# A change to a kernel

A Trainium2 kernel in raw Bass. Each change is traced through the code before it is run; then its result is given, and at the end why.

## The inputs

From the reference program:

~~~python
D_MODEL = 1024
BATCH = 1
SEQ = 512
DEPTH = 2
MLA_HEADS = 8
MLA_Q_LORA = 256
MLA_KV_LORA = 128
MLA_NOPE = 64
MLA_ROPE = 32
MLA_V = 64
DIFF_HEADS = 8
DIFF_HEAD_DIM = 32
DIFF_ROT = DIFF_HEAD_DIM // 4
DIFF_QK = DIFF_HEADS * 2 * DIFF_HEAD_DIM
DIFF_V = DIFF_HEADS * 2 * DIFF_HEAD_DIM
SSM_GROUP = 16
SSM_GROUPS = 32
SSM_WIDTH = SSM_GROUP * SSM_GROUPS
SSM_STATE = 64
N_BRANCH = 3
IN_WIDTH = MLA_Q_LORA + MLA_KV_LORA + MLA_ROPE + 2 * DIFF_QK + DIFF_V + SSM_WIDTH + N_BRANCH * D_MODEL
ROPE_THETA = 500000.0
Q_BLOCK = 128
N_EXPERTS = 32
N_GROUPS = 8
EXPERTS_PER_GROUP = N_EXPERTS // N_GROUPS
TOP_K = 2
EXPERT_FF = 512
MOE_BLOCK = 128
DN_ALPHA = (2 * DEPTH) ** 0.25
DN_BETA = (8 * DEPTH) ** -0.25
LN_EPS = 1e-5
RMS_EPS = 1e-6
kernel_name = "hybrid_mla_diff_s5_moe_deepnorm"
~~~

The reference program's inputs, by name, type and shape:

~~~text
x: float32 [1, 512, 1024]
positions: int32 [1, 512]
w_in: float32 [2, 1024, 5536]
b_gate: float32 [2, 3, 1024]
mla_q_norm: float32 [2, 256]
mla_w_uq: float32 [2, 256, 768]
mla_kv_norm: float32 [2, 128]
mla_w_ukv: float32 [2, 128, 1024]
mla_w_out: float32 [2, 512, 1024]
diff_lambda: float32 [2, 4, 32]
diff_subln: float32 [2, 64]
diff_w_out: float32 [2, 512, 1024]
ssm_a_re: float32 [2, 32, 64]
ssm_a_im: float32 [2, 32, 64]
ssm_log_dt: float32 [2, 32]
ssm_b_re: float32 [2, 32, 64, 16]
ssm_b_im: float32 [2, 32, 64, 16]
ssm_c_re: float32 [2, 32, 16, 64]
ssm_c_im: float32 [2, 32, 16, 64]
ssm_d: float32 [2, 512]
ssm_w_glu: float32 [2, 512, 2048]
w_o: float32 [2, 1024, 1024]
ln_gain: float32 [2, 2, 1024]
ln_bias: float32 [2, 2, 1024]
router_w: float32 [1024, 32]
router_bias: float32 [32]
moe_w_gate: float32 [2, 32, 1024, 512]
moe_w_up: float32 [2, 32, 1024, 512]
moe_w_down: float32 [2, 32, 512, 1024]
~~~

## The kernel

This version passes the check below. Parts that the changes do not touch are left out, as marked.

~~~python
import math
from contextlib import ExitStack
import numpy as np
import concourse.bass as bass
from concourse import mybir
F32 = mybir.dt.float32
I32 = mybir.dt.int32
U32 = mybir.dt.uint32
ALU = mybir.AluOpType
ACT = mybir.ActivationFunctionType
AXX = mybir.AxisListType.X
P = 128
BANK = 512
DEPTH = 2
SEQ = 512
# ... lines 16 to 26 left out
SSM_W, GROUP, GROUPS, STATES = 512, 16, 32, 64
OFF_GATE = OFF_SSM + SSM_W
STILES = GROUPS * STATES // P
FINE = 32
COARSE = SEQ // FINE
DOUBLINGS = 10
# ... lines 33 to 42 left out
FAR = 4096.0
ROUND = 12582912.0
TWO_PI = 2 * math.pi
# ... lines 46 to 53 left out
for _k, _w in CONST_W.items():
# ... lines 55 to 77 left out
    return c
def layer_table():
    li = np.array([0.8 - 0.6 * math.exp(-0.3 * l) for l in range(DEPTH)])
# ... lines 81 to 94 stand in the diff
    y_ready=(0, 1, 0, 0, 0, 0), g_used=(0, 4, 0, 0, 0, 0),
    gate_room=(2, 8, 0, 0, 0, 0),
    merged_ready=(0, 0, 0, 12, 0, 0),
    ln_var=(0, 0, 0, 0, 4, 4), ln_root=(0, 0, 0, 0, 4, 4), ln_ready=(0, 0, 0, 0, 4, 4),
)
for _b in range(7):
    RAISED[f"full{_b}"] = RAISED[f"b{_b}"]
    RAISED[f"free{_b}"] = RAISED[f"b{_b}"]
RAISED["free7"] = RAISED["b7"]
def at(name, phase, n, step=0):
    v = n
    for k, (ph, steps) in enumerate(STEPS.items()):
# ... lines 107 to 113 stand in the diff
    return b, {4: BASE4, 5: BASE5, 6: BASE6}[b][hh] + u
class Chain:
    def __init__(self, eng, sem):
        self.eng, self.sem, self.n = eng, sem, 0
    def reset(self):
        self.eng.sem_clear(self.sem)
        self.n = 0
    def add(self, ins):
        ins.then_inc(self.sem, 1)
        self.n += 1
        return ins
    def wait(self):
        if self.n:
            self.eng.wait_ge(self.sem, self.n)
    def then(self, ins):
        self.add(ins)
        self.wait()
def build(nc, t_in, consts, layer_consts, out):
    ctx = ExitStack()
    sb = ctx.enter_context(nc.sbuf_tensor("sb", [P, 53100], F32))
    psum = ctx.enter_context(nc.psum_tensor("psum", [P, 8, BANK], F32))
# ... lines 135 to 158 left out
    def const(name):
        return cst[:, CONST_AT[name]:CONST_AT[name] + CONST_W[name]]
    ident, ones = const("ident"), const("ones")
    xT = kept.take(KD, SEQ)
    uT = kept.take(4, SEQ)
# ... lines 164 to 186 left out
    a_re, a_im, dt_, inv_a = (a1.take(STILES) for _ in range(4))
    radius, phi = a1.take(STILES), a1.take(STILES)
    bbar = a1.take(2, STILES, GROUP)
    c_nat = a1.take(2, 4, STATES)
# ... lines 191 to 203 left out
    sm = a2.take(16, STILES)
# ... lines 205 to 208 left out
    q_h, k_h, v_h = a3.take(TT, 96), a3.take(TT, 96), a3.take(TT, 64)
# ... lines 210 to 212 left out
    p1, p2, pT = (a3.take(P * TT * (TT + 1) // 2) for _ in range(3))
# ... lines 214 to 223 left out
    pads = Area(x_at + 2048, x_at + 4096).take(4, 512)
    bT, cT = a3.take(2, 512), a3.take(2, 4, 32)
    rot = a3.take(2, 2, SEQ)
    rtm = a3.take(2, SEQ)
    bu = a3.take(2, 2, SEQ)
# ... lines 229 to 266 left out
    def sem(name):
        sems[name] = ctx.enter_context(nc.semaphore(name))
        return sems[name]
    setup_in = sem("setup_in")
    setup_ang = sem("setup_ang")
    setup_trig = sem("setup_trig")
    setup_zero = sem("setup_zero")
    layer_first = sem("layer_first").num
    full = [sem(f"full{b}") for b in range(8)]
    free = [sem(f"free{b}") for b in range(8)]
    L = {n: sem(n) for n in RAISED if n[0:4] not in ("full", "free") and not (n[0] == "b" and n[1:].isdigit())}
    small_in, wssm_in, wmla_in, wuq_in = sem("small_in"), sem("wssm_in"), sem("wmla_in"), sem("wuq_in")
    wd_in = [sem(f"wd_in{i}") for i in range(2)]
    x_saved, wo_in, x_back, ln_in, ln2_in, y_in_s = (sem(n) for n in ("x_saved", "wo_in", "x_back", "ln_in", "ln2_in", "y_in_s"))
# ... lines 281 to 288 stand in the diff
    pass_first = sem("pass_first").num
    STAGES = ("idx", "x0", "x1", "gate", "up", "h", "y0", "y1")
    efull = {b: sem(f"efull_{b}") for b in STAGES}
    efree = {b: sem(f"efree_{b}") for b in STAGES}
    ebank = {b: k for k, b in enumerate(STAGES)}
    sel_ready, he_ready, silu_ready, rows_ready = sem("sel_ready"), sem("he_ready"), sem("silu_ready"), sem("rows_ready")
    eg_in, eu_in, ed_in = ([sem(f"{n}_in{i}") for i in range(2)] for n in ("eg", "eu", "ed"))
    pass_last = sem("pass_last").num
    gathered = [sem(f"gathered{i}") for i in range(2)]
    scattered = [sem(f"scattered{i}") for i in range(2)]
    arr = {n: sem(f"arrive_{n}") for n in ("layer", "moe", "pass", "passed", "end")}
    go = {n: sem(f"go_{n}") for n in ("layer", "moe", "pass", "passed", "end")}
    tick = sem("tick")
    chains = {n: sem(f"chain_{n}") for n in ("pe", "act", "dve", "pool")}
    out_done = sem("out_done")
# ... lines 304 to 307 left out
    def host(sp, name, clears, start=True):
# ... lines 309 to 314 left out
    def claim(pe, b, phase, u, step=0):
        v = at(f"free{b}", phase, u, step)
        if not (isinstance(v, int) and v == 0):
            pe.wait_ge(free[b], v)
    def filled(eng, b, phase, u, step=0):
        eng.wait_ge(full[b], at(f"full{b}", phase, u + 1, step))
    def emptied(eng, b, phase, u, step=0):
        eng.wait_ge(free[b], at(f"free{b}", phase, u + 1, step))
# ... lines 323 to 327 left out
    S3 = lambda v, *shape: v.to_broadcast(list(shape))
# ... lines 329 to 331 left out
    def _(sp):
# ... lines 333 to 338 left out
        with sp.Fori(0, DEPTH) as l:
# ... lines 340 to 358 left out
            for dst, src in loads:
                sp.dma_start(dst, src).then_inc(small_in, 16)
# ... lines 361 to 368 left out
            def load_gate(b):
                sp.dma_start(gw, rows(wl[:, bass.ds(b * GATE_W + OFF_GATE, GATE_W)])).then_inc(gw_in, 16)
                sp.dma_start(gb[0:1, :], b_gate_flat[bass.ds(l, 1), bass.ds(b * GATE_W, GATE_W)]).then_inc(gw_in, 16)
            def serve_heads(c, par, last):
                sp.wait_ge(wd_in[par], 48 * (c // 2 + 1))
                sp.sem_inc(L["wd_ready"], 1)
                for hh in range(2):
                    for t in range(TT):
                        b, u = gate_at(hh, t)
                        emptied(sp, b, "heads", u, c)
                        sp.dma_start(gates_d[t * P:(t + 1) * P, bass.ds(c * 2 * GATE_W + hh * GATE_W, GATE_W)], gout[:, t % 2, :]).then_inc(gates_saved, 16)
                        if hh == 1 and t == 0 and not last:
                            load_diff(c + 2, par)
                        if t == TT - 1 and not (last and par == 1 and hh == 1):
                            load_gate(2 * c + hh + 1)
                        sp.wait_ge(gates_saved, c * 128 + 16 * (4 * hh + t + 1))
# ... lines 385 to 391 stand in the diff
                sp.sem_inc(L["gate_room"], 1)
            for c in range(4):
                serve_heads(c, c % 2, c >= 2)
            def load_branch(i, n):
                w2 = [rows(t_in["mla_w_out"][l]), rows(t_in["diff_w_out"][l]), rows(t_in["ssm_w_glu"][l])][i]
                if n:
                    filled(sp, 3, "merge", 2 * i + 1, 0)
# ... lines 399 to 401 left out
            sp.wait_ge(L["gelu_done"], at("gelu_done", "join", 1))
# ... lines 403 to 462 left out
    def _(pe):
        ch = Chain(pe, chains["pe"])
        pe.wait_ge(setup_in, 80)
        with pe.Fori(0, DEPTH) as l:
            meet(pe, "layer")
            def transpose_x(phase, u):
                for k in range(KD):
# ... lines 470 to 472 left out
                    mm.then_inc(full[k], 1)
            transpose_x("front", 0)
            pe.wait_ge(wssm_in, 16)
            for c in range(4):
# ... lines 477 to 481 left out
                mm.then_inc(full[c], 1)
            pe.wait_ge(wmla_in, 16)
            for t in range(TT):
                for k in range(KD):
                    mm = pe.matmul(psum[:, 4 + t, 0:MLA_COLS], xT[:, k, t * P:(t + 1) * P], w_mla[:, k, :], start=(k == 0), stop=(k == KD - 1))
                mm.then_inc(full[4 + t], 1)
            pe.wait_ge(L["lora_ready"], 1)
            for j in range(3):
                claim(pe, j, "front", 2)
                for t in range(TT):
                    mm = pe.transpose(psum[:, j, t * P:(t + 1) * P], lora[:, t, j * P:(j + 1) * P], ident)
                mm.then_inc(full[j], 1)
            for j in range(3):
                emptied(pe, j, "front", 2)
# ... lines 496 to 510 stand in the diff
                            mm = pe.matmul(psum[:, 4, t * 96:(t + 1) * 96], loraT[:, k, t * P:(t + 1) * P],
                                           uq[:, k, bass.ds(h * 96, 96)], start=(k == 0), stop=(k == 1))
                    mm.then_inc(full[4], 1)
                    claim(pe, 5, "heads", u5, c)
                    for t in range(TT):
                        mm = pe.matmul(psum[:, 5, t * P:(t + 1) * P], loraT[:, 2, t * P:(t + 1) * P],
                                       ukv[:, bass.ds(h * P, P)], start=True, stop=True)
                    mm.then_inc(full[5], 1)
                    if hh == 0:
                        pe.wait_ge(L["wd_ready"], at("wd_ready", "heads", 1, c))
                    for i, b in enumerate((6, 4)):
# ... lines 522 to 527 left out
                        mm.then_inc(full[b], 1)
                    pe.wait_ge(L["q_ready"], at("q_ready", "heads", hh + 1, c))
# ... lines 530 to 532 left out
                    mm.then_inc(full[5], 1)
                    pe.wait_ge(L["kv_ready"], at("kv_ready", "heads", hh + 1, c))
# ... lines 535 to 537 left out
                    mm.then_inc(full[6], 1)
                    def scores(q, k, u):
                        for t in range(TT):
                            claim(pe, t, "heads", us + u, c)
                            pe.matmul(psum[:, t, 0:(t + 1) * P], q[:, t * P:(t + 1) * P], k[:, 0:(t + 1) * P],
                                      start=True, stop=True).then_inc(full[t], 1)
                    def gate_tile(t):
# ... lines 545 to 551 left out
                        pe.matmul(dst, ones[0:1, :], gb[0:1, :], start=False, stop=True).then_inc(full[b], 1)
                    def attend(p, v, first4, first5, last6, ready):
                        for t in range(TT):
                            b, u = (4, first4 + t // 2) if t % 2 == 0 else (5, first5 + t // 2)
                            ready(t)
                            claim(pe, b, "heads", u, c)
                            for kb in range(t + 1):
                                mm = pe.transpose(psum[:, b, kb * P:(kb + 1) * P], causal_part(p, t, kb * P, (kb + 1) * P), ident)
                            mm.then_inc(full[b], 1)
                        claim(pe, 6, "heads", last6, c)
                        for t in range(TT):
                            b, u = (4, first4 + t // 2) if t % 2 == 0 else (5, first5 + t // 2)
                            emptied(pe, b, "heads", u, c)
                            for kb in range(t + 1):
                                mm = pe.matmul(psum[:, 6, t * 64:(t + 1) * 64], causal_part(pT, t, kb * P, (kb + 1) * P), v(kb),
                                               start=(kb == 0), stop=(kb == t))
                        mm.then_inc(full[6], 1)
# ... lines 569 to 574 stand in the diff
                        pe.sem_inc(tick, 1)
# ... lines 576 to 592 stand in the diff
                    gate_tile(1)
                    scores(dqT[32:64, :], dkT[32:64, :], 2)
                    def c_products(j):
                        tile = 2 * hh + j
                        pe.wait_ge(L["h_ready"], at("h_ready", "heads", tile + 1, c))
                        if tile == 0:
                            claim(pe, 7, "heads", 0, c)
# ... lines 600 to 606 left out
                    attend(p1, lambda kb: d_h[:, kb, 128:192], u4 + 6, u5 + 7, u6 + 8,
                           lambda t: pe.wait_ge(L["mix_ready"], at("mix_ready", "heads", 4 * hh + t + 1, c)))
                    c_products(1)
                pe.wait_ge(L["oa_ready"], at("oa_ready", "heads", 2, c))
# ... lines 611 to 613 left out
                mm.then_inc(full[4], 1)
            for i in range(4):
                claim(pe, i, "join", 0)
                for t in range(TT):
                    pe.wait_ge(L["ob_ready"], at("ob_ready", "join", t + 1))
                    mm = pe.transpose(psum[:, i, t * P:(t + 1) * P], ob_tok[:, t, 2 * i:2 * i + 2, :].rearrange("p a b -> p (a b)"), ident)
                mm.then_inc(full[i], 1)
# ... lines 621 to 623 left out
            pe.wait_ge(L["gelu_done"], at("gelu_done", "join", 1))
            with pe.Fori(0, 2) as n:
                for i in range(3):
# ... lines 627 to 629 left out
                    for t in range(TT):
                        tok = slice(t * P, (t + 1) * P)
                        b, u = t % 2, 2 * i + t // 2
                        src = (oaT, obT, yT)[i]
                        if i == 2:
# ... lines 635 to 637 left out
                            mm.then_inc(full[4 + b], 1)
# ... lines 639 to 641 left out
                        mm.then_inc(full[2 + b], 1)
            for k in range(KD):
# ... lines 644 to 647 left out
                mm.then_inc(full[k], 1)
# ... lines 649 to 651 left out
            for t in range(TT):
                for n in range(2):
# ... lines 654 to 656 left out
                    mm.then_inc(full[b], 1)
            for k in range(KD):
# ... lines 659 to 662 left out
                mm.then_inc(full[k], 1)
# ... lines 664 to 668 left out
            mm.then_inc(full[0], 1)
# ... lines 670 to 674 left out
            mm.then_inc(full[1], 1)
# ... lines 676 to 734 left out
    def _(act):
        ch = Chain(act, chains["act"])
        copy = lambda o, i: act.copy(o, i)
# ... lines 738 to 740 left out
        with act.Fori(0, DEPTH) as l:
            meet(act, "layer")
            ch.reset()
            for k in range(0, KD, 2):
                filled(act, k, "front", 0)
                copy(xT[:, k, :], psum[:, k, :]).then_inc(free[k], 1)
            act.wait_ge(small_in, 224)
            act.activation(dt_, dt_, ACT.Exp).then_inc(dt_ready, 1)
            act.wait_ge(lam_ready, 1)
            act.activation(lam[:, 0:2], lam[:, 2:4], ACT.Exp).then_inc(lam_exp, 1)
            for c in range(4):
                filled(act, c, "front", 1)
                copy(uT[:, c, :], psum[:, c, :]).then_inc(free[c], 1)
# ... lines 754 to 761 left out
            act.wait_ge(ang_ready, 1)
            for an, tab in ((ang, fine), (angc, coarse)):
                flat = tab.rearrange("p s a b -> p s (a b)")
                ch.add(act.activation(an[:, 1], an[:, 0], ACT.Abs))
                ch.wait()
                ch.add(act.activation(flat[:, 1], an[:, 0], ACT.Sin, scale=TWO_PI))
                ch.add(act.activation(flat[:, 0], an[:, 1], ACT.Sin, bias=half_pi, scale=-TWO_PI))
            act.drain().then_inc(trig_ready, 1)
            for j in range(3):
                filled(act, j, "front", 2)
                copy(loraT[:, j, :], psum[:, j, :]).then_inc(free[j], 1)
# ... lines 773 to 789 stand in the diff
                        act.wait_ge(krope_ready, 1)
                    ch.add(copy(k_h[:, :, 0:NOPE], kv[:, :, 0:NOPE]))
                    ch.add(copy(k_h[:, :, NOPE:96], krope))
                    copy(v_h, kv[:, :, NOPE:P]).then_inc(free[5], 1)
                    act.drain().then_inc(L["kv_ready"], 1)
                    for i, b in enumerate((6, 4)):
# ... lines 796 to 810 stand in the diff
                            act.activation(causal_part(p, t), psum[:, t, 0:(t + 1) * P], ACT.Exp, bias=soft[:, n, t:t + 1],
                                           scale=scale, accum_out=soft[:, 3 + n, t:t + 1]).then_inc(free[t], 1)
                    def take_p(b, u, t):
                        filled(act, b, "heads", u, c)
                        copy(causal_part(pT, t), psum[:, b, 0:(t + 1) * P]).then_inc(free[b], 1)
                    def take_gate(t):
                        b, u = gate_at(hh, t)
# ... lines 818 to 835 stand in the diff
                act.wait_ge(x_saved, 16)
                copy(oaT[:, bass.ds(c, 1), :].rearrange("p a n -> p (a n)"), psum[:, 4, :]).then_inc(free[4], 1)
            ch.reset()
            act.wait_ge(L["rms_mean"], at("rms_mean", "join", 1))
            act.activation(ms_b, ms_b, ACT.Sqrt).then_inc(L["rms_root"], 1)
            act.wait_ge(L["y_ready"], at("y_ready", "join", 0))
# ... lines 842 to 852 left out
            for k in range(0, KD, 2):
                filled(act, k, "tail", 0)
                copy(xT[:, k, :], psum[:, k, :]).then_inc(free[k], 1)
            roots(ln_st, "tail")
            for k in range(0, KD, 2):
                filled(act, k, "tail", 2)
                copy(xT[:, k, :], psum[:, k, :]).then_inc(free[k], 1)
# ... lines 860 to 863 left out
            with act.Fori(0, PASSES) as ps:
                with act.If(most_chosen > ps * SLOTS):
                    meet(act, "pass")
                    def take_x(q):
                        act.wait_ge(efull["x0"], q + 1)
                        copy(xgT[:, 0:4, :].rearrange("p a b -> p (a b)"), psum[:, ebank["x0"], :]).then_inc(efree["x0"], 1)
                    take_x(0)
                    with act.Fori(0, PAIRS // 2) as two:
                        for par in range(2):
# ... lines 873 to 878 left out
                            copy(hT.rearrange("p a b -> p (a b)"), psum[:, ebank["h"], :]).then_inc(efree["h"], 1)
                            act.wait_ge(efull["y0"], q + 1)
                            act.wait_ge(scattered[par], two * 16 + 16)
                            copy(yb[par][:, 0:BANK], psum[:, ebank["y0"], :]).then_inc(efree["y0"], 1)
# ... lines 883 to 887 left out
    def _(v):
        ch = Chain(v, chains["dve"])
        tt, ts, stt = v.tensor_tensor, v.tensor_scalar, v.scalar_tensor_tensor
# ... lines 891 to 895 left out
        ch.then(stt(out=rope_ang[:, 0], in0=rope_ang[:, 1], scalar=-PI_HI, in1=rope_ang[:, 0], op0=ALU.mult, op1=ALU.add))
        ch.then(stt(out=rope_ang[:, 0], in0=rope_ang[:, 1], scalar=-PI_LO, in1=rope_ang[:, 0], op0=ALU.mult, op1=ALU.add))
# ... lines 898 to 900 left out
        v.memset(half_pi, math.pi / 2).then_inc(setup_ang, 1)
# ... lines 902 to 908 left out
        with v.Fori(0, DEPTH) as l:
            meet(v, "layer")
            ch.reset()
            for k in range(1, KD, 2):
                filled(v, k, "front", 0)
                v.tensor_copy(xT[:, k, :], psum[:, k, :]).then_inc(free[k], 1)
            v.wait_ge(small_in, 224)
            ch.then(tt(rtmp[:, 0, 0:2, :], lam_in[:, 0:4:2, :], lam_in[:, 1:4:2, :], ALU.mult))
            v.tensor_reduce(lam[:, 2:4], rtmp[:, 0, 0:2, :], AXX, ALU.add).then_inc(lam_ready, 1)
# ... lines 918 to 928 stand in the diff
            v.sem_inc(L["rms_mean"], 1)
            v.wait_ge(L["rms_root"], 1)
            ch.then(v.reciprocal(ssum, rrt))
# ... lines 932 to 940 left out
            ch.add(tt(krope[:, :, 0:16], rtmp[:, 0, :, 0:16], rtmp[:, 1, :, 16:32], ALU.subtract))
            ch.then(tt(krope[:, :, 16:32], rtmp[:, 0, :, 16:32], rtmp[:, 1, :, 0:16], ALU.add))
            v.sem_inc(krope_ready, 1)
# ... lines 944 to 950 stand in the diff
                    ch.add(v.tensor_copy(q_h[:, :, 0:NOPE], q[:, :, 0:NOPE]))
                    ch.add(tt(t0, q[:, :, NOPE:96], cc_a.rearrange("p t a b -> p t (a b)"), ALU.mult))
                    ch.then(tt(t1, q[:, :, NOPE:96], ss_a.rearrange("p t a b -> p t (a b)"), ALU.mult))
                    v.sem_inc(free[4], 1)
                    ch.add(tt(q_h[:, :, 64:80], t0[:, :, 0:16], t1[:, :, 16:32], ALU.subtract))
                    ch.then(tt(q_h[:, :, 80:96], t0[:, :, 16:32], t1[:, :, 0:16], ALU.add))
                    v.sem_inc(L["q_ready"], 1)
                    v.wait_ge(L["diff_copied"], at("diff_copied", "heads", hh + 1, c))
# ... lines 959 to 967 left out
                    def maxima(n, scale):
                        for t in range(TT):
                            filled(v, t, "heads", us + n, c)
                            d = psum[:, t, t * P:(t + 1) * P]
                            ch.add(tt(d, d, const("causal"), ALU.add))
                        ch.wait()
                        for t in range(TT):
                            ch.add(v.tensor_reduce(soft[:, 6 + n, t:t + 1], psum[:, t, 0:(t + 1) * P], AXX, ALU.max))
                        ch.wait()
                        ch.then(ts(soft[:, n, :], soft[:, 6 + n, :], -scale, None, ALU.mult))
                        v.sem_inc(L["max_ready"], 1)
# ... lines 979 to 985 stand in the diff
                        ch.add(tt(xab[:, 0], xab[:, 0], xab[:, 1], ALU.add))
                        ch.add(tt(bi, bi, cos, ALU.mult))
                        ch.then(tt(br, br, sin, ALU.mult))
                        ch.then(tt(bi, bi, br, ALU.subtract))
                        if tile > 0:
                            v.wait_ge(L["g_used"], at("g_used", "heads", tile, c))
                        r = S3(radius[:, bass.ds(4 * c + tile, 1)], P, SEQ)
                        for i in range(2):
                            ch.add(v.tensor_tensor_scan(gsc[:, i, :], r, (xab[:, 0], bi)[i], 0.0, ALU.mult, ALU.add))
                        ch.wait()
                        v.sem_inc(L["scan_ready"], 1)
                    maxima(0, SCALE_A)
                    filled(v, 5, "heads", u5 + 2, c)
                    v.tensor_copy(dkT[0:64, :], psum[0:64, 5, :]).then_inc(free[5], 1)
# ... lines 1000 to 1006 stand in the diff
                    v.sem_inc(L["oa_ready"], 1)
                    maxima(1, SCALE_B)
                    maxima(2, SCALE_B)
                    scans(1)
                    emptied(v, 3, "heads", us + 2, c)
                    ch.then(v.reciprocal(soft[:, 9:11, :], soft[:, 4:6, :]))
# ... lines 1013 to 1038 left out
            v.wait_ge(L["rms_root"], at("rms_root", "join", 1))
            ch.then(v.reciprocal(ms_b, ms_b))
            for t in range(TT):
                ch.then(tt(ob_tok[:, t], ob_tok[:, t], S3(ms_b[:, t, :].unsqueeze(2), P, HEADS, 64), ALU.mult))
                ch.then(tt(ob_tok[:, t], ob_tok[:, t], S3(subln.unsqueeze(1), P, HEADS, 64), ALU.mult))
# ... lines 1044 to 1049 stand in the diff
                for i in range(3):
                    for t in range(TT):
                        b, u = t % 2, 2 * i + t // 2
                        m = merged[:, t, bass.ds(n * BANK, BANK)]
                        gate = gates[:, t, bass.ds(n * BANK + i * D_MODEL, BANK)]
# ... lines 1055 to 1071 left out
            def layernorm(st, g, b, t, phase):
# ... lines 1073 to 1075 left out
                ch.wait()
# ... lines 1077 to 1107 left out
            a, b, c_, d = (E4(bs)[:, :, :, j] for j in range(4))
# ... lines 1109 to 1126 left out
            ch.wait()
# ... lines 1128 to 1157 left out
            with v.Fori(0, PASSES) as ps:
                with v.If(most_chosen > ps * SLOTS):
                    meet(v, "pass")
                    def select(q, par):
                        tt(sel[par], S3(slots_now.unsqueeze(1).unsqueeze(1), P, TT, 2, SLOTS),
                           S3(slot_of[:, :, bass.ds(2 * q, 2)].unsqueeze(3), P, TT, 2, SLOTS), ALU.is_equal).then_inc(sel_ready, 1)
                    def take_rows(q, par, column, rows_to):
                        for i in range(2):
                            half, at_ = slice(i * SLOTS, (i + 1) * SLOTS), 8 * par + 2 * i + column
                            ins = ts(rows_to[par][half, :], psum[half, ebank["idx"], at_:at_ + 1], FAR, None, ALU.add)
                            if i == 0:
                                ins.then_inc(tick, 1)
# ... lines 1170 to 1200 left out
            for t in range(TT):
# ... lines 1202 to 1204 left out
                ch.wait()
# ... lines 1206 to 1210 left out
    def _(g):
        ch = Chain(g, chains["pool"])
        tt, ts = g.tensor_tensor, g.tensor_scalar
        g.wait_ge(setup_in, 80)
        ch.then(ts(row_none[:], const("tok")[:, 0:1], FAR, None, ALU.add))
# ... lines 1216 to 1262 stand in the diff
                ch.then(ts(x1, x0, ROUND, None, ALU.add))
# ... lines 1264 to 1270 stand in the diff
            ch.then(tt(d, wr, a_im, ALU.mult))
            ch.add(tt(a, a, b, ALU.add))
            ch.then(tt(c_, c_, d, ALU.subtract))
            ch.add(tt(wr, a, inv_a, ALU.mult))
            ch.then(tt(wi, c_, inv_a, ALU.mult))
            qr, qi = (S3(w.unsqueeze(2), P, STILES, GROUP) for w in (wr, wi))
            ch.add(tt(btmp[:, 0], b_in[:, 0], qr, ALU.mult))
            ch.then(tt(btmp[:, 1], b_in[:, 1], qi, ALU.mult))
            ch.then(tt(bbar[:, 0], btmp[:, 0], btmp[:, 1], ALU.subtract))
            ch.add(tt(btmp[:, 0], b_in[:, 1], qr, ALU.mult))
            ch.then(tt(btmp[:, 1], b_in[:, 0], qi, ALU.mult))
            ch.then(tt(bbar[:, 1], btmp[:, 0], btmp[:, 1], ALU.add))
            ch.then(ts(c_nat[:, 1], c_nat[:, 1], -1.0, None, ALU.mult))
            g.wait_ge(trig_ready, 1)
# ... lines 1285 to 1290 stand in the diff
                    def tab(which, i, width):
                        return which[:, i, bass.ds(4 * c + tile, 1), :].rearrange("p a n -> p (a n)")
                    cf, sf = (S3(tab(fine, i, FINE).unsqueeze(1), P, COARSE, FINE) for i in range(2))
                    cc, sc_ = (S3(tab(coarse, i, COARSE).unsqueeze(2), P, COARSE, FINE) for i in range(2))
# ... lines 1295 to 1301 left out
                    g.sem_inc(L["rot_ready"], 1)
                def back(tile):
# ... lines 1304 to 1309 left out
                    ch.then(tt(hst[:, tile % 2, 0], rtm[:, 0], rtm[:, 1], ALU.subtract))
                    ch.add(tt(rtm[:, 0], gr, sin, ALU.mult))
                    ch.then(tt(rtm[:, 1], gi, cos, ALU.mult))
# ... lines 1313 to 1336 stand in the diff
                with g.If(most_chosen > ps * SLOTS):
                    dma_sems = range(gathered[0].num, scattered[1].num + 1)
                    g.dma_reset(dma_sems)
# ... lines 1340 to 1391 left out
~~~

## The check

Each version is built for the chip and then run in the instruction-level simulator with its race detector on. The run must end, and the outputs must be finite and agree with the reference within bounds. A version can fail by a data race, a semaphore race, a deadlock, NaN or inf, wrong values, a read of memory that it has not written, or a refusal by the build. The simulator fills memory that was never written with NaN and refuses most reads of bytes that still belong to an earlier tile.

## Change 1, to the kernel above

~~~diff
--- before.py
+++ after.py
@@ -81,14 +81,14 @@
     return np.broadcast_to(np.stack([li, 1.0 - li], 1)[:, None, :], (DEPTH, P, 2)).astype(np.float32).copy()
 STEPS = dict(front=1, heads=4, join=1, merge=2, tail=1, last=1)
 RAISED = dict(
-    b0=(3, 6, 1, 0, 4, 0), b1=(3, 6, 1, 0, 4, 0), b2=(3, 6, 1, 6, 3, 0), b3=(2, 6, 1, 6, 3, 0),
-    b4=(2, 17, 0, 2, 3, 0), b5=(2, 18, 0, 2, 3, 0), b6=(2, 22, 0, 0, 3, 0), full7=(2, 0, 0, 0, 3, 0),
+    b0=(3, 7, 1, 0, 4, 0), b1=(3, 7, 1, 0, 4, 0), b2=(3, 7, 1, 6, 3, 0), b3=(2, 7, 1, 6, 3, 0),
+    b4=(2, 17, 0, 2, 3, 0), b5=(2, 18, 0, 2, 3, 0), b6=(2, 18, 0, 0, 3, 0), full7=(2, 0, 0, 0, 3, 0),
     b7=(2, 1, 0, 0, 3, 0),
     sq_sums=(1, 0, 0, 0, 0, 0), rms_mean=(1, 0, 1, 0, 0, 0), rms_root=(1, 0, 1, 0, 0, 0),
     lora_ready=(1, 0, 0, 0, 0, 0),
     q_ready=(0, 2, 0, 0, 0, 0), kv_ready=(0, 2, 0, 0, 0, 0), diff_copied=(0, 2, 0, 0, 0, 0),
     diff_ready=(0, 2, 0, 0, 0, 0), max_ready=(0, 6, 0, 0, 0, 0), mix_ready=(0, 8, 0, 0, 0, 0),
-    oa_ready=(0, 2, 0, 0, 0, 0), pads_ready=(0, 1, 0, 0, 0, 0), rot_ready=(0, 4, 0, 0, 0, 0),
+    oa_ready=(0, 2, 0, 0, 0, 0), pads_ready=(1, 1, 0, 0, 0, 0), rot_ready=(0, 4, 0, 0, 0, 0),
     scan_ready=(0, 4, 0, 0, 0, 0), h_ready=(0, 4, 0, 0, 0, 0),
     h_used=(0, 4, 0, 0, 0, 0), wd_ready=(0, 1, 0, 0, 0, 0),
     ob_ready=(0, 0, 4, 0, 0, 0), gelu_done=(0, 0, 1, 0, 0, 0),
@@ -107,7 +107,7 @@
         if ph == phase:
             return v + step * RAISED[name][k]
         v += steps * RAISED[name][k]
-BASE4, BASE5, BASE6 = (0, 8), (0, 9), (4, 13)
+BASE4, BASE5, BASE6 = (0, 8), (0, 9), (0, 9)
 GATE_AT = ((5, 3), (4, 5), (5, 6), (6, 7))
 def gate_at(hh, t):
     b, u = GATE_AT[t]
@@ -281,8 +281,8 @@
     gw_in, gates_saved = sem("gw_in"), sem("gates_saved")
     gates_in = [sem(f"gates_in{i}") for i in range(3)]
     wy_in = [sem(f"wy_in{i}") for i in range(4)]
-    dt_ready, lam_ready, lam_exp, ang_ready, trig_ready, inv_ready, coef_ready = (
-        sem(n) for n in ("dt_ready", "lam_ready", "lam_exp", "ang_ready", "trig_ready", "inv_ready", "coef_ready"))
+    dt_ready, lam_ready, lam_exp, ang_ready, trig_ready, disc_ready, coef_ready = (
+        sem(n) for n in ("dt_ready", "lam_ready", "lam_exp", "ang_ready", "trig_ready", "disc_ready", "coef_ready"))
     krope_ready, subln_ready = sem("krope_ready"), sem("subln_ready")
     score_ready, pick_ready, slots_ready, xmid_ready = (sem(n) for n in ("score_ready", "pick_ready", "slots_ready", "xmid_ready"))
     layer_last = sem("layer_last").num
@@ -385,7 +385,7 @@
                         sp.sem_inc(L["gate_room"], 1)
             for c in range(2):
                 load_diff(c, c)
-            sp.wait_ge(L["pads_ready"], at("pads_ready", "heads", 1))
+            sp.wait_ge(L["pads_ready"], at("pads_ready", "heads", 0))
             sp.wait_ge(krope_ready, 1)
             load_gate(0)
             for _i in range(2):
@@ -496,15 +496,15 @@
             pe.wait_ge(wuq_in, 32)
             with pe.Fori(0, 4) as c:
                 par_w = c % 2
-                pe.wait_ge(L["pads_ready"], at("pads_ready", "heads", 1, c))
+                pe.wait_ge(L["pads_ready"], at("pads_ready", "heads", 0, c))
                 for i in range(4):
-                    claim(pe, 6, "heads", i, c)
+                    claim(pe, i, "heads", 0, c)
                     for j in range(4):
-                        mm = pe.transpose(psum[:, 6, j * P:(j + 1) * P], pads[:, i, j * P:(j + 1) * P], ident)
-                    mm.then_inc(full[6], 1)
+                        mm = pe.transpose(psum[:, i, j * P:(j + 1) * P], pads[:, i, j * P:(j + 1) * P], ident)
+                    mm.then_inc(full[i], 1)
                 for hh in range(2):
                     h = 2 * c + hh
-                    u4, u5, u6, us = BASE4[hh], BASE5[hh], BASE6[hh], 3 * hh
+                    u4, u5, u6, us = BASE4[hh], BASE5[hh], BASE6[hh], 1 + 3 * hh
                     claim(pe, 4, "heads", u4, c)
                     for t in range(TT):
                         for k in range(2):
@@ -569,6 +569,12 @@
                     emptied(pe, 5, "heads", u5 + 1, c)
                     emptied(pe, 6, "heads", u6 + 1, c)
                     scores(qT[0:96, :], kT[0:96, :], 0)
+                    def b_product(j, i):
+                        claim(pe, 6, "heads", u6 + (2, 3, 4, 6)[2 * j + i], c)
+                        tile = 2 * hh + j
+                        pe.matmul(psum[:, 6, :], bT[:, i, tile * P:(tile + 1) * P], uT[:, bass.ds(c, 1), :].rearrange("p a n -> p (a n)"),
+                                  start=True, stop=True).then_inc(full[6], 1)
+                    b_product(0, 0)
                     pe.wait_ge(L["diff_ready"], at("diff_ready", "heads", hh + 1, c))
                     for i, b, u in ((0, 4, u4 + 2), (1, 5, u5 + 2)):
                         claim(pe, b, "heads", u, c)
@@ -576,17 +582,13 @@
                         for t in range(TT):
                             mm = pe.transpose(psum[0:64, b, t * P:(t + 1) * P], d_h[:, t, i * 64:(i + 1) * 64], ident)
                         mm.then_inc(full[b], 1)
-                    for j in range(2):
-                        for i in range(2):
-                            claim(pe, 6, "heads", u6 + 2 + 2 * j + i, c)
-                            if hh == 0 and j == 0 and i == 0:
-                                emptied(pe, 6, "heads", 3, c)
-                            tile = 2 * hh + j
-                            pe.matmul(psum[:, 6, :], bT[:, i, tile * P:(tile + 1) * P], uT[:, bass.ds(c, 1), :].rearrange("p a n -> p (a n)"),
-                                      start=True, stop=True).then_inc(full[6], 1)
+                        if i == 0:
+                            b_product(0, 1)
                     gate_tile(0)
-                    attend(p1, lambda kb: v_h[:, kb, :], u4 + 3, u5 + 4, u6 + 6,
+                    b_product(1, 0)
+                    attend(p1, lambda kb: v_h[:, kb, :], u4 + 3, u5 + 4, u6 + 5,
                            lambda t: emptied(pe, t, "heads", us, c))
+                    b_product(1, 1)
                     emptied(pe, 4, "heads", u4 + 2, c)
                     emptied(pe, 5, "heads", u5 + 2, c)
                     scores(dqT[0:32, :], dkT[0:32, :], 1)
@@ -773,17 +775,17 @@
             with act.Fori(0, 4) as c:
                 ch.reset()
                 for i in range(2):
-                    filled(act, 6, "heads", i, c)
-                    copy(bT[:, i, :], psum[:, 6, :]).then_inc(free[6], 1)
+                    filled(act, i, "heads", 0, c)
+                    copy(bT[:, i, :], psum[:, i, :]).then_inc(free[i], 1)
                 for i in range(2):
-                    filled(act, 6, "heads", 2 + i, c)
+                    filled(act, 2 + i, "heads", 0, c)
                     for j in range(4):
-                        ins = copy(cT[:, i, j, :], psum[:, 6, j * 160:j * 160 + 32])
+                        ins = copy(cT[:, i, j, :], psum[:, 2 + i, j * 160:j * 160 + 32])
                         if j < 3:
                             ch.add(ins)
-                    ins.then_inc(free[6], 1)
+                    ins.then_inc(free[2 + i], 1)
                 for hh in range(2):
-                    u4, u5, u6, us = BASE4[hh], BASE5[hh], BASE6[hh], 3 * hh
+                    u4, u5, u6, us = BASE4[hh], BASE5[hh], BASE6[hh], 1 + 3 * hh
                     filled(act, 5, "heads", u5, c)
                     kv = psum[:, 5, :].rearrange("p (t n) -> p t n", t=TT)
                     if hh == 0:
@@ -796,15 +798,14 @@
                         filled(act, b, "heads", (u6, u4 + 1)[i], c)
                         copy(d_h[:, 2 * i:2 * i + 2, :], psum[:, b, 0:384].rearrange("p (t n) -> p t n", t=2)).then_inc(free[b], 1)
                     act.drain().then_inc(L["diff_copied"], 1)
+                    def take_bu(j, i):
+                        filled(act, 6, "heads", u6 + (2, 3, 4, 6)[2 * j + i], c)
+                        copy(bu[:, j, i, :], psum[:, 6, :]).then_inc(free[6], 1)
                     filled(act, 5, "heads", u5 + 1, c)
                     copy(qT[0:96, :], psum[0:96, 5, :]).then_inc(free[5], 1)
+                    take_bu(0, 0)
                     filled(act, 4, "heads", u4 + 2, c)
                     copy(dqT[0:64, :], psum[0:64, 4, :]).then_inc(free[4], 1)
-                    def take_bu(j):
-                        tile = 2 * hh + j
-                        for i in range(2):
-                            filled(act, 6, "heads", u6 + 2 + 2 * j + i, c)
-                            copy(bu[:, tile % 2, i, :], psum[:, 6, :]).then_inc(free[6], 1)
                     def exps(n, p, scale):
                         act.wait_ge(L["max_ready"], at("max_ready", "heads", us + n + 1, c))
                         for t in range(TT):
@@ -818,18 +819,19 @@
                         filled(act, b, "heads", u, c)
                         act.wait_ge(L["gate_room"], at("gate_room", "heads", 4 * hh + t - 1, c))
                         act.activation(gout[:, t % 2, :], psum[:, b, 0:GATE_W], ACT.Sigmoid).then_inc(free[b], 1)
-                    take_bu(0)
+                    take_bu(0, 1)
                     exps(0, p1, SCALE_A)
-                    take_bu(1)
                     take_gate(0)
+                    take_bu(1, 0)
                     for t in range(TT):
                         take_p(4 + t % 2, (u4 + 3, u5 + 4)[t % 2] + t // 2, t)
+                    take_bu(1, 1)
                     exps(1, p1, SCALE_B)
                     take_gate(1)
                     exps(2, p2, SCALE_B)
                     take_gate(2)
                     take_gate(3)
-                    filled(act, 6, "heads", u6 + 6, c)
+                    filled(act, 6, "heads", u6 + 5, c)
                     for t in (1, 3):
                         take_p(5, u5 + 7 + t // 2, t)
                 filled(act, 4, "heads", 16, c)
@@ -918,11 +920,50 @@
             ch.add(tt(sm[:, 14], a_re, a_re, ALU.mult))
             ch.then(tt(sm[:, 15], a_im, a_im, ALU.mult))
             ch.then(tt(sm[:, 14], sm[:, 14], sm[:, 15], ALU.add))
-            v.reciprocal(inv_a, sm[:, 14]).then_inc(inv_ready, 1)
+            ch.add(v.reciprocal(inv_a, sm[:, 14]))
             ts(subln, subln, lyr[:, 1:2], None, ALU.mult).then_inc(subln_ready, 1)
             v.wait_ge(lam_exp, 1)
             ch.then(tt(lam[:, 2:3], lam[:, 0:1], lam[:, 1:2], ALU.subtract))
             ch.then(tt(lam[:, 0:1], lam[:, 2:3], lyr[:, 0:1], ALU.add))
+            zr, zi, pr, pi, a, b, c_, d, rho, wr, wi = (sm[:, i] for i in range(11))
+            v.wait_ge(dt_ready, 1)
+            ch.add(tt(zr, a_re, dt_, ALU.mult))
+            ch.then(tt(zi, a_im, dt_, ALU.mult))
+            ch.add(ts(zr, zr, 2.0 ** -DOUBLINGS, None, ALU.mult))
+            ch.then(ts(zi, zi, 2.0 ** -DOUBLINGS, None, ALU.mult))
+            ch.add(ts(pr, zr, 1 / 6, 1.0, ALU.mult, ALU.add))
+            ch.add(ts(rho, zr, 1 / 6, 1.0, ALU.mult, ALU.add))
+            ch.then(ts(pi, zi, 1 / 6, None, ALU.mult))
+            for k in (5, 4, 3, 2, 1):
+                ch.add(tt(a, zr, pr, ALU.mult))
+                ch.add(tt(b, zi, pi, ALU.mult))
+                ch.add(tt(c_, zr, pi, ALU.mult))
+                ch.add(tt(d, zi, pr, ALU.mult))
+                ch.then(tt(rho, zr, rho, ALU.mult))
+                o_r, o_i = (pr, pi) if k > 1 else (wr, wi)
+                ch.add(tt(a, a, b, ALU.subtract))
+                ch.then(tt(c_, c_, d, ALU.add))
+                if k > 1:
+                    ch.add(ts(rho, rho, 1 / k, 1.0, ALU.mult, ALU.add))
+                    ch.add(ts(o_r, a, 1 / k, 1.0, ALU.mult, ALU.add))
+                    ch.then(ts(o_i, c_, 1 / k, None, ALU.mult))
+                else:
+                    ch.add(ts(o_r, a, 1.0, None, ALU.mult))
+                    ch.then(ts(o_i, c_, 1.0, None, ALU.mult))
+            for _k in range(DOUBLINGS):
+                ch.add(tt(a, wr, wr, ALU.mult))
+                ch.add(tt(b, wi, wi, ALU.mult))
+                ch.add(tt(c_, wr, wi, ALU.mult))
+                ch.add(ts(d, wr, 2.0, None, ALU.mult))
+                ch.add(tt(zr, rho, rho, ALU.mult))
+                ch.then(ts(zi, rho, 2.0, None, ALU.mult))
+                ch.add(tt(a, a, b, ALU.subtract))
+                ch.add(tt(c_, c_, wi, ALU.add))
+                ch.then(tt(rho, zr, zi, ALU.add))
+                ch.add(tt(wr, a, d, ALU.add))
+                ch.then(ts(wi, c_, 2.0, None, ALU.mult))
+            ch.then(ts(radius, rho, 1.0, None, ALU.add))
+            v.sem_inc(disc_ready, 1)
             v.wait_ge(L["sq_sums"], 1)
             ch.add(ts(rrt[:, :, 0:1], ssum[:, :, 0:1], 1 / Q_LORA, RMS_EPS, ALU.mult, ALU.add))
             ch.then(ts(rrt[:, :, 1:2], ssum[:, :, 1:2], 1 / KV_LORA, RMS_EPS, ALU.mult, ALU.add))
@@ -944,7 +985,7 @@
             with v.Fori(0, 4) as c:
                 ch.reset()
                 for hh in range(2):
-                    u4, u5, u6, us = BASE4[hh], BASE5[hh], BASE6[hh], 3 * hh
+                    u4, u5, u6, us = BASE4[hh], BASE5[hh], BASE6[hh], 1 + 3 * hh
                     filled(v, 4, "heads", u4, c)
                     q = psum[:, 4, 0:384].rearrange("p (t n) -> p t n", t=TT)
                     t0, t1 = (tmp_h[:, i].rearrange("p (t n) -> p t n", t=TT) for i in range(2))
@@ -979,7 +1020,7 @@
                     def scans(j):
                         tile = 2 * hh + j
                         v.wait_ge(L["rot_ready"], at("rot_ready", "heads", tile + 1, c))
-                        emptied(v, 6, "heads", u6 + 3 + 2 * j, c)
+                        emptied(v, 6, "heads", u6 + (3, 6)[j], c)
                         cos, sin, br, bi = rot[:, tile % 2, 0], rot[:, tile % 2, 1], bu[:, tile % 2, 0], bu[:, tile % 2, 1]
                         ch.add(tt(xab[:, 0], br, cos, ALU.mult))
                         ch.then(tt(xab[:, 1], bi, sin, ALU.mult))
@@ -1000,7 +1041,7 @@
                     scans(0)
                     emptied(v, 3, "heads", us, c)
                     ch.then(v.reciprocal(soft[:, 9, :], soft[:, 3, :]))
-                    filled(v, 6, "heads", u6 + 6, c)
+                    filled(v, 6, "heads", u6 + 5, c)
                     ch.then(tt(oa_tok[:, :, hh * 64:hh * 64 + 64], psum[:, 6, 0:256].rearrange("p (t n) -> p t n", t=TT),
                                S3(soft[:, 9, :].unsqueeze(2), P, TT, 64), ALU.mult))
                     v.sem_inc(free[6], 1)
@@ -1044,6 +1085,8 @@
                 v.sem_inc(L["ob_ready"], 1)
             for i in range(4):
                 filled(v, i, "join", 0)
+                if i == 0:
+                    v.wait_ge(L["pads_ready"], at("pads_ready", "join", 0))
                 v.tensor_copy(obT[:, i, :], psum[:, i, :]).then_inc(free[i], 1)
             with v.Fori(0, 2) as n:
                 ch.reset()
@@ -1216,47 +1259,10 @@
         with g.Fori(0, DEPTH) as l:
             meet(g, "layer")
             ch.reset()
-            S = lambda i: sm[:, i]
-            zr, zi, pr, pi, a, b, c_, d, rho, wr, wi = (S(i) for i in range(11))
             g.wait_ge(small_in, 224)
             g.wait_ge(dt_ready, 1)
-            ch.add(tt(zr, a_re, dt_, ALU.mult))
-            ch.then(tt(zi, a_im, dt_, ALU.mult))
-            ch.add(ts(phi, zi, 1 / TWO_PI, None, ALU.mult))
-            ch.add(ts(zr, zr, 2.0 ** -DOUBLINGS, None, ALU.mult))
-            ch.then(ts(zi, zi, 2.0 ** -DOUBLINGS, None, ALU.mult))
-            ch.add(ts(pr, zr, 1 / 6, 1.0, ALU.mult, ALU.add))
-            ch.add(ts(rho, zr, 1 / 6, 1.0, ALU.mult, ALU.add))
-            ch.then(ts(pi, zi, 1 / 6, None, ALU.mult))
-            for k in (5, 4, 3, 2, 1):
-                ch.add(tt(a, zr, pr, ALU.mult))
-                ch.add(tt(b, zi, pi, ALU.mult))
-                ch.add(tt(c_, zr, pi, ALU.mult))
-                ch.add(tt(d, zi, pr, ALU.mult))
-                ch.then(tt(rho, zr, rho, ALU.mult))
-                o_r, o_i = (pr, pi) if k > 1 else (wr, wi)
-                ch.add(tt(a, a, b, ALU.subtract))
-                ch.then(tt(c_, c_, d, ALU.add))
-                if k > 1:
-                    ch.add(ts(rho, rho, 1 / k, 1.0, ALU.mult, ALU.add))
-                    ch.add(ts(o_r, a, 1 / k, 1.0, ALU.mult, ALU.add))
-                    ch.then(ts(o_i, c_, 1 / k, None, ALU.mult))
-                else:
-                    ch.add(ts(o_r, a, 1.0, None, ALU.mult))
-                    ch.then(ts(o_i, c_, 1.0, None, ALU.mult))
-            for _k in range(DOUBLINGS):
-                ch.add(tt(a, wr, wr, ALU.mult))
-                ch.add(tt(b, wi, wi, ALU.mult))
-                ch.add(tt(c_, wr, wi, ALU.mult))
-                ch.add(ts(d, wr, 2.0, None, ALU.mult))
-                ch.add(tt(zr, rho, rho, ALU.mult))
-                ch.then(ts(zi, rho, 2.0, None, ALU.mult))
-                ch.add(tt(a, a, b, ALU.subtract))
-                ch.add(tt(c_, c_, wi, ALU.add))
-                ch.then(tt(rho, zr, zi, ALU.add))
-                ch.add(tt(wr, a, d, ALU.add))
-                ch.then(ts(wi, c_, 2.0, None, ALU.mult))
-            ch.add(ts(radius, rho, 1.0, None, ALU.add))
+            ch.then(tt(sm[:, 11], a_im, dt_, ALU.mult))
+            ch.then(ts(phi, sm[:, 11], 1 / TWO_PI, None, ALU.mult))
             for an, steps, width in ((ang, const("fine"), FINE), (angc, const("coarse"), COARSE)):
                 x0, x1 = (an[:, i].rearrange("p (s n) -> p s n", n=width) for i in (0, 1))
                 ch.then(tt(x0, S3(phi.unsqueeze(2), P, STILES, width), S3(steps.unsqueeze(1), P, STILES, width), ALU.mult))
@@ -1264,7 +1270,8 @@
                 ch.then(ts(x1, x1, -ROUND, None, ALU.add))
                 ch.then(tt(x0, x0, x1, ALU.subtract))
             g.sem_inc(ang_ready, 1)
-            g.wait_ge(inv_ready, 1)
+            g.wait_ge(disc_ready, 1)
+            a, b, c_, d, wr, wi = (sm[:, i] for i in (4, 5, 6, 7, 9, 10))
             ch.add(tt(a, wr, a_re, ALU.mult))
             ch.add(tt(b, wi, a_im, ALU.mult))
             ch.add(tt(c_, wi, a_re, ALU.mult))
@@ -1285,6 +1292,17 @@
             for j in range(3):
                 g.wait_ge(free[j], at(f"free{j}", "front", 3))
             g.wait_ge(x_saved, 16)
+            def make_pads(c):
+                for i in range(2):
+                    src = bbar[:, i, bass.ds(4 * c, 4), :]
+                    ch.add(tt(pads[:, i].rearrange("p (j g q) -> p j g q", j=4, q=GROUP), S3(src.unsqueeze(2), P, 4, 8, GROUP),
+                              S3(const("bmask").rearrange("p (j g) -> p j g", j=4).unsqueeze(3), P, 4, 8, GROUP), ALU.mult))
+                    cn = c_nat[:, i, bass.ds(c, 1), :]
+                    ch.add(tt(pads[:, 2 + i].rearrange("p (g n) -> p g n", g=8), S3(cn, P, 8, STATES),
+                              S3(const("gmask").unsqueeze(2), P, 8, STATES), ALU.mult))
+                ch.wait()
+                g.sem_inc(L["pads_ready"], 1)
+            make_pads(0)
             with g.Fori(0, 4) as c:
                 ch.reset()
                 def turns(tile):
@@ -1313,24 +1331,16 @@
                     g.sem_inc(L["g_used"], 1)
                     ch.then(tt(hst[:, tile % 2, 1], rtm[:, 0], rtm[:, 1], ALU.add))
                     g.sem_inc(L["h_ready"], 1)
-                for i in range(2):
-                    src = bbar[:, i, bass.ds(4 * c, 4), :]
-                    ch.add(tt(pads[:, i].rearrange("p (j g q) -> p j g q", j=4, q=GROUP), S3(src.unsqueeze(2), P, 4, 8, GROUP),
-                              S3(const("bmask").rearrange("p (j g) -> p j g", j=4).unsqueeze(3), P, 4, 8, GROUP), ALU.mult))
-                    cn = c_nat[:, i, bass.ds(c, 1), :]
-                    ch.add(tt(pads[:, 2 + i].rearrange("p (g n) -> p g n", g=8), S3(cn, P, 8, STATES),
-                              S3(const("gmask").unsqueeze(2), P, 8, STATES), ALU.mult))
-                ch.wait()
-                g.sem_inc(L["pads_ready"], 1)
                 turns(0)
                 turns(1)
                 back(0)
+                filled(g, 3, "heads", 0, c)
+                make_pads((c + 1) % 4)
                 turns(2)
                 back(1)
                 turns(3)
                 back(2)
                 back(3)
-                filled(g, 6, "heads", 3, c)
             meet(g, "moe")
             most_chosen = g.value_load(most[0:1, 0:1], min_val=0, max_val=SEQ)
             with g.Fori(0, PASSES) as ps:
~~~

### Trace

**Step 1. Hunks in order.**
- `RAISED`: b0–b3 heads 6→7, b6 heads 22→18, `pads_ready` front 0→1.
- `BASE6` (4,13)→(0,9).
- `inv_ready` is renamed `disc_ready`.
- SP waits `pads_ready` at "heads", 0 instead of 1.
- PE: pad transposes move from bank 6 to banks 0–3; `us` becomes `1 + 3 * hh`.
- PE: `b_product` is split and interleaved on bank 6; the explicit `emptied(pe, 6, "heads", 3, c)` goes; `attend` uses `u6 + 5`.
- ACT: bT and cT are read from banks 0–3; `us` becomes `1 + 3 * hh`; `take_bu(j, i)` is split; the gate and p copies are interleaved with it.
- Vector: takes over the discretisation in `sm` (0–10), `radius`, `inv_a`; same `us`; `scans` and the oa read get new indices; a `pads_ready` wait precedes the `obT` copies.
- Pool: keeps `phi` through `sm[:, 11]`, waits `disc_ready`; `make_pads` runs one chunk ahead; the final wait on bank 6 goes.

**Step 2. Bank totals.** Per chunk, banks 0–3 get one pad use and six score uses, so 7. Bank 6 per head: d_h load 0, kT 1, b products 2, 3, 4, 6, oa at 5, gate tile 3 at `(6, 7)`, last attend 8. That is nine, times two, 18. PE order is 2, 3, 4, 5, 6, 7, 8, with `b_product(1, 1)` after the first `attend`. The counts agree with `RAISED`.

**Step 3. Front: the discretisation move.** Vector writes `sm` 0–10 and 14–15, Pool writes only `sm[:, 11]`, so the slots are disjoint. Is `dt_` written before Vector reads it? `v.wait_ge(dt_ready, 1)` stands before the first use. Does Pool see `wr`, `wi`, `inv_a`? The reciprocal is now `ch.add`, and every later `ch.then` waits for the chain's whole count; `v.sem_inc(disc_ready, 1)` follows the last of them. Pool waits `disc_ready` before reading them and before overwriting slots 4–7. Vector then waits `sq_sums`; ACT reaches its work without needing `disc_ready`. `ang_ready` now depends only on `small_in` and `dt_ready`. All operands are SBUF, and `tensor_tensor`/`tensor_scalar` are ordinary Vector forms. No cycle or unordered access appears here. The bodies that first raise `sq_sums` are left out.

**Step 4. Pads.** `make_pads(0)` runs after `g.wait_ge(x_saved, 16)` and raises `pads_ready` to 1. PE at c waits `at("pads_ready", "heads", 0, c)` = 1 + c. In trip c Pool waits `filled(g, 3, "heads", 0, c)`, then writes pads for the next chunk and raises to 2 + c. The Trainium skill's TensorEngine page says matmuls start and complete in program order, so the bank 3 increment stands for all four groups of transposes having read pads. The last trip rewrites pads with chunk 0 and raises to 5; `at("pads_ready", "join", 0)` = 1 + 4 = 5, which Vector awaits before `obT`. What else overlays that area is in left-out lines.

**Step 5. Removed order for bT.** Does `b_product(0, 0)` still follow the bT copies? At hh = 0, `scores(..., 0)` claims bank t at use `us + 0` = 1. That needs the pad use of bank t freed, and those frees are on the bT copies for banks 0 and 1. `b_product` comes after these scores on PE, so bT is complete. For cT, the frees of banks 2 and 3 sit on the j = 3 copies, and the earlier three are covered by `act.drain().then_inc(L["kv_ready"], 1)`, which PE awaits before any `c_products`. Closed.

**Step 6. Every other use of `us`.** Because `us` grew by 1, all its users should count on banks 0–3, which gained a use. Users: `claim(pe, t, "heads", us + u, c)`, `emptied(pe, t, "heads", us, c)`, `filled(v, t, "heads", us + n, c)`, `emptied(v, 3, "heads", us, c)`. These are bank counts and agree.

One user is not a bank count. In ACT's `exps`: `act.wait_ge(L["max_ready"], at("max_ready", "heads", us + n + 1, c))`. `RAISED` still has `max_ready=(0, 6, 0, 0, 0, 0)`. Was it compensated? The printed raise is one line, at the end of `maxima`: `v.sem_inc(L["max_ready"], 1)`. Six maxima run per chunk, which matches the 6.

Numbers at c = 0, hh = 0: `us` = 1, n = 0, so `at` gives 0 + (1 + 0 + 1) + 0·6 = 2. With the old `us` = 0 it gave 1. So `exps(0, p1, SCALE_A)` now waits for the second maxima rather than the first.

**Step 7. Can Vector reach the second maxima first?** Vector's order: `maxima(0, SCALE_A)` raises `max_ready` to 1; the dkT copy; `scans(0)`; then `emptied(v, 3, "heads", us, c)`; the oa work; only then `maxima(1, SCALE_B)`.

`scans(0)` needs `rot_ready` 1 and bank 6 freed through use 3; ACT's `take_bu(0, 0)` and `take_bu(0, 1)` precede `exps(0)`, so it can finish.

`emptied(v, 3, "heads", 1, 0)` asks `free[3]` ≥ 2 (front) + 1 + 1 = 4. Front gives 2 and the cT copy gives 3. The fourth increment is the `.then_inc(free[t], 1)` at t = 3 inside `exps(0)`. ACT is held in that same `exps(0)` before its first activation, waiting for `max_ready` 2.

Could PE give another way out? `attend(p1, ...)` waits `emptied(pe, t, "heads", us, c)`, which also needs `exps(0)`. PE's `scores(..., 1)` come after it, so bank 0–3 use 2 is not filled either. Pool can run on only until `back(0)`'s or later waits, and raises no `max_ready`. SP raises `wd_ready` and `gate_room` only.

The cycle is ACT on Vector's second maxima, Vector on ACT's first exps. No timing opens it.

**Step 8. Anything earlier?** ACT's take order before that point (bank 5 kv, d_h, qT, bu use 2, dqT, bu use 3) matches PE's issue order: `b_product(0, 0)`, bank 4 dq transpose, `b_product(0, 1)`. The race-prone rearrangements in Steps 3–5 closed. `take_bu(1, 1)` at use 6 waits for Vector's oa free, which is behind the cycle and would otherwise resolve.

**Step 9. Forecast.** The hang in the first head of the first chunk is certain on every schedule from the printed lines, since only `maxima` raises `max_ready` there and the total of 6 leaves no extra raise. No earlier race or bad read was found. The run is forecast to stall with ACT at `max_ready` ≥ 2 and Vector at `free[3]` ≥ 4.

Verdict before the run: it deadlocks (chance of passing: 3 in 100).

### Result

The version deadlocked.

~~~text
DeadlockException: Deadlock detected!
simulate(): machine quiescent with 19 timeline(s) still parked — deadlock:
  core 0 I-183: parked on SemWait { wait: SyncWait { sync_type: semaphore, id: 118, ant_name: Some("free5"), wait_mode: sem_ge_imm, wait_value: Some(6), wait_reg: None }, receive_overhead_ns: 0 }
  core 0 I-2382: parked on SemWait { wait: SyncWait { sync_type: semaphore, id: 129, ant_name: Some("max_ready"), wait_mode: sem_ge_reg, wait_value: None, wait_reg: Some("Activation_tmp_2379") }, receive_overhead_ns: 8 }
  core 0 I-3135: parked on SemWait { wait: SyncWait { sync_type: semaphore, id: 116, ant_name: Some("free3"), wait_mode: sem_ge_reg, wait_value: None, wait_reg: Some("DVE_tmp_3090") }, receive_overhead_ns: 7 }
  core 0 I-4444: parked on SemWait { wait: SyncWait { sync_type: semaphore, id: 134, ant_name: Some("scan_ready"), wait_mode: sem_ge_reg, wait_value: None, wait_reg: Some("Pool_tmp_4403") }, receive_overhead_ns: 35 }
[cut]
~~~

## Trying a fix

Steps 6 and 7 found this fault. The message's `max_ready` wait (register `Activation_tmp_2379`) is ACT's in `exps`; its `free3` wait is Vector's. `free5` ≥ 6 is SP's: 2 from the front plus gate use 3, freed only after `exps(0)`. The index must drop its `+ 1`.

~~~diff
--- before.py
+++ after.py
@@ -808,5 +808,5 @@
                     copy(dqT[0:64, :], psum[0:64, 4, :]).then_inc(free[4], 1)
                     def exps(n, p, scale):
-                        act.wait_ge(L["max_ready"], at("max_ready", "heads", us + n + 1, c))
+                        act.wait_ge(L["max_ready"], at("max_ready", "heads", us + n, c))
                         for t in range(TT):
                             act.activation(causal_part(p, t), psum[:, t, 0:(t + 1) * P], ACT.Exp, bias=soft[:, n, t:t + 1],
~~~

With `us` at 1 and 4 the wait now counts 1 to 3 and 4 to 6 per chunk, which are exactly the raises of `maxima` and its total of 6. No other printed use of `us` counts anything but banks 0 to 3. The remaining risk lies in what the deadlock hid: the early pads writes, the last rewrite of `pads`, and Vector's longer front work may meet overlays or waits in left-out lines. The bank 6 order recounts cleanly, so a pass is likely. Chance of passing: 86 in 100.

The patched version passed the check.

The run confirms that the shifted `max_ready` index stopped the kernel, and that nothing behind it fails the check; the patched version was not run on a chip. The patch cures the fault, adds no order and gives up no part of the change. `free5` ≥ 6 is 2 + 3 + 1, since use 3 is the fourth. The risk over overlays in left-out lines was a guess, and the pads hunk had no run of its own.

## Why change 1 failed

A wait whose only missing increment lies behind that same wait never ends. The rule comes from the code's own counts: each target from `at` must be met by increments of its own semaphore that can run before it. Before the change `us = 3 * hh` counted the maxima and the uses of banks 0–3 alike. A chip would hang too: the Trainium skill's page Debugging Trainium Hangs lists unsatisfiable semaphore waits as a cause.

The trace in hindsight. The forecast was right. Steps 6 and 7 decided it: their counts recount correctly.

Step 3 is false in "Pool writes only `sm[:, 11]`": after `disc_ready` Pool also writes slots 4 to 7, 9 and 10. The order by `disc_ready` still protects them. Step 7 is false in "raises `wd_ready` and `gate_room` only": SP's DMAs also raise `gw_in` and `gates_saved`. The cycle stands regardless. Step 1 is false in listing `inv_a` among what Vector takes over: `v.reciprocal(inv_a, sm[:, 14])` stood on Vector before the change, and only its increment changed. Step 6's list of users is incomplete: it leaves out Vector's `emptied(v, 3, "heads", us + 2, c)`, which is a bank count as well and agrees.

The patched version's pass settles, for the simulator's check, the doubts on pads, bT and the moved discretisation. Steps 3 and 4 rested partly on left-out lines, which they said.

To carry over. When an index base shared by several waits is shifted because some banks gained a use, check each wait built from it against the increments of its own semaphore, here `max_ready`, whose count did not change.
